# A change to a kernel

A Trainium2 kernel in raw Bass. Each change is traced through the code before it is run; then its result is given, and at the end why.

## The inputs

From the reference program:

~~~python
D_MODEL = 1024
BATCH = 1
SEQ = 1024
DEPTH = 1
PLE_DIM = 256
EPS = 1e-6
N_HEADS = 8
QK_NOPE = 64
QK_ROPE = 32
QK_HEAD = QK_NOPE + QK_ROPE
V_HEAD = 64
Q_LORA = 256
KV_LORA = 128
ROPE_THETA = 10000.0
Q_BLOCK = 128
ATTN_WIDTH = N_HEADS * V_HEAD
POOL_WINDOWS = (2, 4, 8, 16)
POOL_GROUPS = 4
POOL_WIDTH = 512
POOL_GROUP_DIM = POOL_WIDTH // POOL_GROUPS
N_EXPERTS = 32
TOP_K = 4
D_EXPERT = 1024
SWIGLU_ALPHA = 1.702
SWIGLU_LIMIT = 7.0
EXPERT_BLOCK = 128
IN_SPLITS = (Q_LORA, Q_LORA + KV_LORA, Q_LORA + KV_LORA + QK_ROPE,
             Q_LORA + KV_LORA + QK_ROPE + POOL_WIDTH)
IN_PROJ_WIDTH = Q_LORA + KV_LORA + QK_ROPE + POOL_WIDTH + 2 * D_MODEL
kernel_name = "hybrid_mla_pool_moe_ple_block"
~~~

The reference program's inputs, by name, type and shape:

~~~text
x: float32 [1, 1024, 1024]
p: float32 [1, 1, 1024, 256]
positions: int32 [1, 1024]
g_mix: float32 [1, 1024]
w_in: float32 [1, 1024, 2976]
g_q_lat: float32 [1, 256]
w_q_b: float32 [1, 256, 768]
g_kv_lat: float32 [1, 128]
w_kv_b: float32 [1, 128, 1024]
g_q_head: float32 [1, 96]
g_k_nope: float32 [1, 64]
g_k_rope: float32 [1, 32]
w_pool: float32 [1, 4, 128, 128]
pool_scale: float32 [1, 512]
w_attn_out: float32 [1, 512, 1024]
w_pool_out: float32 [1, 512, 1024]
w_o: float32 [1, 1024, 1024]
g_ffn: float32 [1, 1024]
w_router: float32 [1, 1024, 32]
b_router: float32 [1, 32]
w_gate_up: float32 [1, 32, 1024, 2048]
b_gate_up: float32 [1, 32, 2048]
w_down: float32 [1, 32, 1024, 1024]
b_down: float32 [1, 32, 1024]
g_ple: float32 [1, 1024]
w_ple_gate: float32 [1, 1024, 1024]
w_ple: float32 [1, 256, 1024]
~~~

## The kernel

This version passes the check below. Parts that the changes do not touch are left out, as marked.

~~~python
from contextlib import ExitStack
import numpy as np
import concourse.bass as bass
from concourse import mybir
ALU = mybir.AluOpType
ACT = mybir.ActivationFunctionType
AX = mybir.AxisListType
F32 = mybir.dt.float32
BF16 = mybir.dt.bfloat16
I32 = mybir.dt.int32
U32 = mybir.dt.uint32
P = 128
# ... lines 13 to 16 left out
TOP_K = 4
# ... lines 18 to 21 left out
WIDTH = WIDTHS[0]
# ... lines 23 to 50 left out
def build(nc, x, p, positions, g_mix, w_in, g_q_lat, w_q_b, g_kv_lat, w_kv_b, g_q_head, g_k_nope,
          g_k_rope, w_pool, pool_scale, w_attn_out, w_pool_out, w_o, g_ffn, w_router, b_router,
          w_gate_up, b_gate_up, w_down, b_down, g_ple, w_ple_gate, w_ple, out):
    S, D = x.shape[1:]
# ... lines 55 to 76 left out
    ROWS = S * TOP_K
# ... lines 78 to 84 left out
    y_dram = nc.dram_tensor("expert_rows", [S * TOP_K + WIDTH, D], F32).ap()
    item_dram = nc.dram_tensor("items", [ITEM_ROWS, ITEM_FIELDS], I32).ap()
    with ExitStack() as top:
# ... lines 88 to 106 left out
        def wait_value(eng, sem, value):
            if not isinstance(value, int):
                value = eng.to_reg(value)
                eng.wait_ge(always, 1)
            eng.wait_ge(sem, value)
# ... lines 112 to 142 left out
            def sem(n):
                if n not in sems:
                    sems[n] = ctx.enter_context(nc.semaphore(f"{name}_{n}"))
                return sems[n]
# ... lines 147 to 198 left out
        def exps(act, h, s):
            wait_value(act, att("maxes"), T * h + (s + 1))
            width = (s + 1) * P
            act.activation(prob[s % 2][:, 0:width], pairs[s % 2][:, 0:width], ACT.Exp, bias=negmax[s % 2], scale=SCALE,
                           accum_out=total[s % 2]).then_inc(att("exps"), 1)
        late_gate = top.enter_context(nc.semaphore("late_gate"))
        def front():
            ctx, sem = stage("front")
            PAD = POOL_WINDOWS[-1]
            with ctx:
# ... lines 209 to 258 left out
                with nc.Block() as block:
# ... lines 260 to 282 left out
                    def _(pool):
# ... lines 284 to 311 left out
                        def rotate(n, b):
                            wait_value(pool, sem("q_tmp"), n + 1)
                            gq = g_qh.unsqueeze(1)
                            pool.tensor_tensor(q_full[:, bass.ds(n, 1), :, 0:NOPE].rearrange("p o h d -> p (o h) d"),
# ... lines 316 to 319 left out
                            c_n = cc[:, bass.ds(n, 1), :].broadcast_to([P, H, ROPE])
                            s_n = sn[:, bass.ds(n, 1), :].broadcast_to([P, H, ROPE])
# ... lines 322 to 326 left out
                            pool.tensor_tensor(q_full[:, bass.ds(n, 1), :, NOPE:HD].rearrange("p o h d -> p (o h) d"),
                                               ra, rb, ALU.add)
                            wait_value(pool, sem("k_tmp"), n + 1)
                            pool.tensor_tensor(k_full[:, bass.ds(n, 1), :, 0:NOPE].rearrange("p o h d -> p (o h) d"),
                                               k_tmp, g_kn.unsqueeze(1).broadcast_to([P, H, NOPE]), ALU.mult).then_inc(sem("pk"), 1)
                            c_1 = cc[:, bass.ds(n, 1), :].rearrange("p o r -> p (o r)")
                            s_1 = sn[:, bass.ds(n, 1), :].rearrange("p o r -> p (o r)")
# ... lines 334 to 339 left out
                            pool.tensor_copy(k_full[:, bass.ds(n, 1), :, NOPE:HD].rearrange("p o h d -> p (o h) d"),
# ... lines 341 to 483 left out
                    def _(act):
# ... lines 485 to 490 left out
                        def scale(n):
# ... lines 492 to 495 left out
                            act.activation(rms[b], ms[b], ACT.Sqrt, bias=eps[:, :]).then_inc(sem("rms"), 1)
# ... lines 497 to 499 left out
                        def latent(n):
                            act.wait_ge(sem("lat_psum"), n + 1)
                            for j, (lo, hi) in enumerate(((0, QL), (QL, QL + KL), (QL + KL, LAT))):
                                act.activation(junk[:, lo:hi], BL[:, lo:hi], ACT.Square, scale=float(hi - lo) ** -0.5,
                                               accum_out=ms3[:, j:j + 1]).then_inc(sem("a_ms3"), 1)
                            act.wait_ge(sem("a_ms3"), 3 * n + 3)
                            act.activation(rms3, ms3, ACT.Sqrt, bias=eps[:, :]).then_inc(sem("rms3"), 1)
# ... lines 507 to 523 left out
                        def head_norms(n):
                            act.wait_ge(sem("msh"), 2 * n + 2)
                            act.activation(rmsh, msh, ACT.Sqrt, bias=eps[:, :]).then_inc(sem("rmsh"), 1)
# ... lines 527 to 589 left out
                    def _(dve):
# ... lines 591 to 672 left out
                        def windows(n):
# ... lines 674 to 680 left out
                            for j in range(G):
                                into, lo = sums[j % 2], 2 * shift - 1
                                dve.tensor_tensor(into[:, j:G, lo:TW], src[:, j:G, lo:TW], src[:, j:G, lo - shift:TW - shift],
# ... lines 684 to 729 left out
        def attend():
            sem = att
            with att_ctx as ctx:
# ... lines 733 to 739 left out
                with nc.Block() as block:
# ... lines 741 to 745 left out
                    def _(pool):
                        def fetch(h, b):
                            if not isinstance(h, int):
                                wait_value(pool, sem("qk_psum"), 4 * h - 4)
                            pool.tensor_copy(qst[b], q_full[:, :, bass.ds(h, 1), :].rearrange("p t o d -> p t (o d)"))
                            pool.tensor_copy(kst[b], k_full[:, :, bass.ds(h, 1), :].rearrange("p t o d -> p t (o d)")
# ... lines 752 to 754 left out
                            pool.tensor_copy(vst[b], v_full[:, :, bass.ds(h, 1), :].rearrange("p t o d -> p t (o d)")
# ... lines 756 to 821 left out
                    def _(act):
# ... lines 823 to 836 left out
                        def keep_out(h, b, pair):
                            wait_value(act, sem("o_psum"), h + 1)
                            rows = attnT[b * V:(b + 1) * V, bass.ds(pair, 1), :].rearrange("p o (q r c) -> p (o q) r c", r=2, c=P)
# ... lines 840 to 873 left out
        def merge():
            ctx, sem = stage("merge")
            with ctx:
# ... lines 877 to 889 left out
                with nc.Block() as block:
                    @block.sync
                    def _(sp):
                        def columns(lo, c):
                            if isinstance(c, int):
                                return slice(lo + c * P, lo + (c + 1) * P)
                            return bass.ds(c * P + lo, P)
# ... lines 897 to 1027 left out
                    def _(pool):
# ... lines 1029 to 1040 left out
                        def add(c):
                            for n in (0, 1):
                                wait_value(pool, sem("psum_read"), 2 * c + (n + 1))
                                pool.tensor_tensor(mT[:, bass.ds(c, 1), n * BANK:(n + 1) * BANK].rearrange("p o s -> p (o s)"),
# ... lines 1045 to 1063 left out
        def load_gate_up(eng, e, c):
            for w, at in ((wg, c * CW), (wu, FF + c * CW)):
                eng.dma_start(w[c], w_gate_up[bass.ds(e, 1)][:, :, at:at + CW].rearrange("o (k p) n -> p (o k) n", p=P)).then_inc(w_gu_here[c], 16)
        def load_down(eng, e):
            eng.dma_start(wd, w_down[bass.ds(e, 1)].rearrange("o (k p) n -> p (o k) n", p=P)).then_inc(w_dn_here, 16)
# ... lines 1069 to 1078 left out
        def gather_rows(pool, slot, i):
            pool.dma_start(idx_a, list_dram[bass.ds(slot, P), :]).then_inc(rows_listed, 16)
            for q in range(QUARTERS):
                pool.dma_start(idx_b[q * REST:(q + 1) * REST, :], list_dram[bass.ds(slot + P, REST), :]).then_inc(rows_listed, 16)
# ... lines 1083 to 1096 left out
        def route():
            ctx, sem = stage("route")
            with ctx:
# ... lines 1100 to 1122 left out
                with nc.Block() as block:
                    @block.sync
                    def _(sp):
# ... lines 1126 to 1129 left out
                        for n in range(T):
# ... lines 1131 to 1135 left out
                            sp.dma_start(x1_dram[n * P:(n + 1) * P, :], x1[b]).then_inc(sem("stored"), 16)
                            sp.dma_start(h2_dram[n * P:(n + 1) * P, :], h2[b]).then_inc(sem("stored"), 16)
                            sp.wait_ge(sem("stored"), 32 * n + 32)
# ... lines 1139 to 1142 left out
                    def _(pool):
# ... lines 1144 to 1160 left out
                        def fetch(n, b):
                            if not isinstance(n, int):
                                wait_value(pool, x1_psum, n - 1)
                            pool.tensor_copy(mts[b], mT[:, :, bass.ds(n * P, P)]).then_inc(fetched, 1)
                        def scatter(n, b, last=False):
                            pool.tensor_copy(tokb[b], tok[:, bass.ds(n, 1)]).then_inc(sem("tokb"), 1)
# ... lines 1167 to 1182 left out
                        pool.wait_ge(sem("stored"), 32 * T)
# ... lines 1184 to 1237 left out
                    def _(act):
                        def norm(n, b):
# ... lines 1240 to 1242 left out
                            act.activation(rms, ms, ACT.Sqrt, bias=eps[:, :]).then_inc(sem("rms"), 1)
# ... lines 1244 to 1257 left out
                    def _(dve):
# ... lines 1259 to 1288 left out
                        def choose(n, b, last=False):
# ... lines 1290 to 1299 left out
                            dve.tensor_copy(top_all[:, bass.ds(n, 1), :].rearrange("p o e -> p (o e)"), top8)
# ... lines 1301 to 1316 left out
                            dve.tensor_copy(slot_all[:, bass.ds(n, 1), :].rearrange("p o k -> p (o k)"), destf)
                            dve.tensor_copy(e_all[:, bass.ds(n, 1), :].rearrange("p o k -> p (o k)"), idxf)
# ... lines 1319 to 1347 left out
        def experts():
            ctx, sem = stage("ex")
            with ctx:
                y_a = view(arena_a, 2 * D, D)
# ... lines 1352 to 1356 left out
                bias = view(arena_m, 11 * WIDTH, 3 * K)
# ... lines 1358 to 1364 left out
                lo = view(arena_h, 6084, 1)
# ... lines 1366 to 1401 left out
                def field(eng, i, f, lo, hi):
                    where = i * ITEM_FIELDS + f
                    return eng.value_load(items[0:1, bass.ds(where, 1)], min_val=lo, max_val=hi)
                def first_narrow(eng):
                    return field(eng, 0, 3 + NARROW, NARROW + 2, E + S * TOP_K // WIDTH)
                def n_items(eng):
                    return field(eng, 0, 2 + len(WIDTHS), E, E + S * TOP_K // WIDTH)
                with nc.Block() as block:
                    @block.sync
                    def _(sp):
                        def load(i, is_narrow=False):
                            e = field(sp, i, 0, 0, E - 1)
# ... lines 1414 to 1418 left out
                            if is_narrow:
                                wait_value(sp, sem("y_kept"), 3 * i + 3)
                                sp.dma_start(bias_row, b_down[0][bass.ds(e, 1)].partition_broadcast(P).rearrange("p o d -> p (o d)")).then_inc(sem("bias_row"), 16)
# ... lines 1422 to 1443 left out
                    def _(pool):
# ... lines 1445 to 1452 left out
                        with pool.Fori(0, n) as i:
                            wait_value(pool, sem("x_psum"), 2 * i + 2)
                            gather_rows(pool, field(pool, i + 1, 1, 0, SLOTS - P), i + 1)
                        wait_value(pool, rows_here, 32 * n + 32)
                    @block.tensor
                    def _(pe):
                        def turn_x(i, rest):
                            wait_value(pe, rows_here, 32 * i + 32)
                            if not isinstance(i, int):
                                wait_value(pe, sem("y_kept"), 3 * i)
# ... lines 1463 to 1487 left out
                        def down(i, width, during=nothing):
# ... lines 1489 to 1504 left out
                            for d in range(2, K):
# ... lines 1506 to 1510 left out
                                if d == 5:
                                    wait_value(pe, sem("y_kept"), 3 * i + 4)
# ... lines 1513 to 1515 left out
                        def gate_up_rows(i, j):
# ... lines 1517 to 1525 left out
                            for c in range(CH):
# ... lines 1527 to 1532 left out
                                else:
                                    wait_value(pe, sem("y_kept"), 3 * i + 3)
# ... lines 1535 to 1552 left out
                            if c:
                                wait_value(pe, sem("up_b"), 4 * j + 2)
                            for bank, rows in ((YB, (gate_first, gate_last)), (banks[c], (up_first, up_last))):
                                for q in (0, 1):
                                    for u in (0, 1):
                                        m = pe.transpose(bank[:, (2 * q + u) * P:(2 * q + u + 1) * P], rows[u][:, q * P:(q + 1) * P], ident[:, :])
                            m.then_inc(sem("gates_psum"), 1)
                        def turn_x_rows(i, j):
                            wait_value(pe, rows_here, 32 * i + 32)
                            for half, bank in enumerate(x_bank):
                                if half:
                                    wait_value(pe, sem("gated"), 6 * j + 6)
                                for h in range(4):
                                    d = 4 * half + h
                                    m = pe.transpose(bank[:, h * P:(h + 1) * P], xg[:, d * P:(d + 1) * P], ident[:, :])
                                m.then_inc(sem("x_psum"), 1)
                        def down_rows(i):
                            def part(j, k):
                                return pe.matmul(DN[j][:, :], actT[:, k, 0:P], wd[:, k, halves[j]], start=(k == 0), stop=(k == KF - 1))
                            wait_value(pe, w_dn_here, 16 * i + 16)
                            for c in range(CH):
                                for j in (0, 1):
                                    for q in (0, 1):
                                        if j == 0:
                                            wait_value(pe, sem("act"), KF * i + (CT * c + 2 * q + 2))
                                        for k in (CT * c + q, CT * c + 2 + q):
                                            m = part(j, k)
                                    if c == CH - 1:
                                        m.then_inc(sem("dn_psum"), K // 2)
                        def turn_y(before, d, rest):
                            wait_value(pe, sem("yT"), before + 1)
                            at = slice((d % 4) * P, (d % 4 + 1) * P)
                            if rest and d % 4 == 3:
                                h = d // 4
                                pe.transpose(YB[:, h * P:(h + 1) * P], yR[:, 4 * h:4 * h + 4, :].rearrange("p k t -> p (k t)"), ident[:, :])
                            pe.transpose(YA[:, at], yT[:, d, :], ident[:, :]).then_inc(sem("y_psum"), 1)
                        def item(i, width):
                            gate_up(i, width)
                            turn_x(i + 1, width > P)
                            down(i, width)
                        bounds = []
                        def read_bound(step, in_down):
                            if in_down or step >= KF - 3:
                                j = len(bounds)
                                if j == 0:
                                    pe.wait_ge(sem("table"), 32)
                                bounds.append(field(pe, 0, 3 + j, j + 2, E + S * TOP_K // WIDTH))
                        pe.sem_inc(sem("gu_psum"), KF)
                        turn_x(0, True)
                        gate_up(0, WIDTH, read_bound)
                        turn_x(1, True)
                        down(0, WIDTH, read_bound)
                        n = bounds[-1]
                        for first, end, width in zip([1] + bounds[:-2], bounds[:-1], WIDTHS):
                            with pe.Fori(first, end) as i:
                                item(i, width)
                        turn_y(K * bounds[NARROW], K - 1, True)
                        with pe.Fori(0, n - bounds[NARROW]) as j:
                            i = row_item(bounds[NARROW], j)
                            gate_up_rows(i, j)
                            turn_x_rows(i + 1, j)
                            turn_gates(j, 1)
                            down_rows(i)
                        pe.wait_ge(sem("ple"), 64)
                        wait_value(pe, sem("xT_first"), 2 * n + 2)
                        wait_value(pe, sem("xT_last"), n + 1)
                        for q, bank in enumerate(p_bank):
                            half, k = q // 2, q % 2
                            for j in range(4):
                                m = pe.transpose(bank[:, j * P:(j + 1) * P], p_rows[:, 4 * half + j, k * P:(k + 1) * P], ident[:, :])
                            m.then_inc(sem("p_psum"), 1)
                        pe.wait_ge(sem("pT"), KP)
                        embed(pe, 0, (GU[0], GU[1]))
                    @block.scalar
                    def _(act):
                        def keep_x(i):
                            wait_value(act, sem("x_psum"), 2 * i + 1)
                            act.activation(xT[:, 0:4, 0:P], TX[:, :].rearrange("p (k t) -> p k t", t=P), ACT.Copy).then_inc(sem("xT_first"), 1)
                            if isinstance(i, int) and i == 0:
                                act.wait_ge(sem("x_psum"), 2)
# ... lines 1633 to 1638 stand in the diff
                                if c:
                                    wait_value(act, sem("sums"), 6 * j + 3)
                                act.activation(both, own_banks[c][0], ACT.Copy).then_inc(sem("first_kept"), 1)
                            def keep_first(c):
                                wait_value(act, sem("prod"), 12 * j + (6 * c + 3))
                                act.activation(gate_first, own_banks[c][0], ACT.Copy).then_inc(sem("first_kept"), 1)
                            def gates(c):
                                wait_value(act, sem("gates_psum"), 2 * j + (c + 1))
                                for q in (0, 1):
                                    for h in (0, 1):
                                        f = CT * c + 2 * h + q
                                        act.activation(gate_b[q][:, h * P:(h + 1) * P].rearrange("p (u t) -> p u t", u=2), gate_t[:, q, :, h, :],
                                                       ACT.Identity, bias=bias[:, f:f + 1]).then_inc(sem("gate_b"), 1)
                                    wait_value(act, sem("gate_b"), 8 * j + (4 * c + 2 * q + 2))
                                    act.activation(sig_b[q], gate_b[q], ACT.Sigmoid, scale=SWIGLU_ALPHA).then_inc(sem("sig_b"), 1)
                                    for h in (0, 1):
                                        f = KF + CT * c + 2 * h + q
# ... lines 1656 to 1665 stand in the diff
                            act.activation(xT[:, 0:4, 0:P], TX[:, :].rearrange("p (k t) -> p k t", t=P), ACT.Copy).then_inc(sem("xT_first"), 2)
# ... lines 1667 to 1676 stand in the diff
                                act.activation(sg[f % 2], gc[f % 2], ACT.Sigmoid, scale=SWIGLU_ALPHA).then_inc(sem("sg"), 1)
                            keep_x(i + 1)
                            wait_value(act, sem("stored"), 48 * i + 48)
                            for half in (0, 1):
                                wait_value(act, sem("y_psum"), K * i + (4 * half + 5))
                                at = slice(half * BANK, (half + 1) * BANK)
                                act.activation(y_a[:, at], YA[:, :], ACT.Copy).then_inc(sem("y_kept"), 1)
                            act.activation(y_b.rearrange("p h c -> p (h c)"), YB[:, 0:2 * P], ACT.Copy).then_inc(sem("y_kept"), 1)
                            row = 0 if isinstance(i, int) else field(act, i, 2, 0, ROWS)
                            wait_value(act, sem("y_kept"), 3 * i + 6)
                            act.dma_start(y_dram[bass.ds(row, P), :], y_a).then_inc(sem("stored"), 16)
                            for h in (0, 1):
                                to = y_dram[bass.ds(row + P, REST), h * BANK:(h + 1) * BANK]
                                act.dma_start(to.rearrange("r (j c) -> j r c", c=P), y_b[:, h, :]).then_inc(sem("stored"), 16)
                        act.wait_ge(sem("shifted"), 1)
                        act.activation(expo, expo, ACT.Exp).then_inc(sem("expo"), 1)
                        act.sem_inc(sem("stored"), 48)
                        act.sem_inc(sem("y_kept"), 3)
                        keep_x(0)
                        expert_item(0)
                        act.wait_ge(sem("table"), 32)
                        narrow, n = first_narrow(act), n_items(act)
                        with act.Fori(1, narrow) as i:
# ... lines 1700 to 1706 stand in the diff
                            wait_value(dve, sem("x_psum"), 2 * i + 2)
                            dve.tensor_copy(xT[:, 4:8, 0:P], x_bank[1][:, :].rearrange("p (k t) -> p k t", t=P)).then_inc(sem("xT_last"), 1)
                        done = [0]
                        def then(instruction):
                            instruction.then_inc(sem("chain"), 1)
                            done[0] += 1
                            dve.wait_ge(sem("chain"), done[0])
                        def item_table():
                            then(dve.tensor_tensor(cnt, base, start_e, ALU.subtract))
                            dve.tensor_copy(ranked, cnt)
                            dve.tensor_copy(mine, iota_e[:, :])
                            then(dve.tensor_scalar(nit, cnt, 0.0, 1.0, ALU.mult, ALU.add))
                            dve.tensor_scalar(ranked[:, 0:1], cnt[:, 0:1], float(S), None, ALU.add)
                            for j in range(1, (S + WIDTH - 1) // WIDTH):
                                then(dve.scalar_tensor_tensor(nit, cnt, float(j * WIDTH), nit, ALU.is_gt, ALU.add))
                            for j, w in enumerate(WIDTHS[1:]):
                                dve.tensor_scalar(wider[:, j, :], ranked, float(w), None, ALU.is_gt)
                            then(dve.tensor_scalar(wider[:, NW - 1, :], ranked, 0.0, 1.0, ALU.mult, ALU.add))
                            then(dve.tensor_reduce(cls, wider.rearrange("p w e -> p e w"), AX.X, ALU.add))
                            then(dve.scalar_tensor_tensor(key, cls, float(E), iota_e[:, :], ALU.mult, ALU.subtract))
                            dve.tensor_tensor(wider, wider, nit.unsqueeze(1).broadcast_to([P, NW, E]), ALU.mult)
                            then(dve.tensor_tensor(ahead, key.unsqueeze(1).broadcast_to([P, E, E]),
                                                   key.unsqueeze(2).broadcast_to([P, E, E]), ALU.is_gt))
                            dve.tensor_reduce(bounds, wider, AX.X, ALU.add)
                            dve.tensor_tensor(items_ahead, ahead, nit.unsqueeze(1).broadcast_to([P, E, E]), ALU.mult)
                            then(dve.tensor_tensor(ahead, ahead, cnt.unsqueeze(1).broadcast_to([P, E, E]), ALU.mult))
                            dve.tensor_reduce(first, items_ahead, AX.X, ALU.add)
                            then(dve.tensor_reduce(row_e, ahead, AX.X, ALU.add))
                            then(dve.tensor_scalar(chunk, first, part, -1.0, ALU.subtract, ALU.mult))
                            then(dve.tensor_tensor(oh, chunk, nit, ALU.is_lt))
                            then(dve.scalar_tensor_tensor(oh, chunk, 0.0, oh, ALU.is_ge, ALU.mult))
                            dve.tensor_scalar(fields[:, 3:4], bounds[:, 0:1], 2.0, None, ALU.max)
                            then(dve.tensor_tensor(of_item, of_expert, oh.unsqueeze(1).broadcast_to([P, 4, E]), ALU.mult))
                            then(dve.tensor_reduce(item, of_item, AX.X, ALU.add))
                            then(dve.tensor_scalar(lo, item[:, 1:2], float(WIDTH), None, ALU.mult))
                            dve.tensor_copy(fields[:, 0:1], item[:, 0:1])
                            dve.scalar_tensor_tensor(fields[:, 1:2], item[:, 0:1], float(S), lo, ALU.mult, ALU.add)
                            dve.tensor_tensor(fields[:, 2:3], item[:, 3:4], lo, ALU.add)
                            for j in range(1, NW):
                                then(dve.scalar_tensor_tensor(fields[:, 3 + j:4 + j], fields[:, 2 + j:3 + j], 1.0, bounds[:, j:j + 1],
                                                              ALU.add, ALU.max))
                            dve.tensor_copy(fields_i, fields).then_inc(sem("fields"), 1)
                        def gates_and_rows():
                            dve.wait_ge(sem("expo"), 1)
                            then(dve.tensor_reduce(esum, expo, AX.X, ALU.add))
                            then(dve.reciprocal(ersum, esum))
                            then(dve.tensor_tensor(gates_all[:, :, :], expo, ersum.unsqueeze(2).broadcast_to([P, T, TOP_K]), ALU.mult))
                            then(dve.tensor_tensor(shift_e, row_e, start_e, ALU.subtract))
                            then(dve.tensor_tensor(oh_all, iota_e[:, :].unsqueeze(1).broadcast_to([P, T * TOP_K, E]),
                                                   e_all.rearrange("p t k -> p (t k)").unsqueeze(2).broadcast_to([P, T * TOP_K, E]), ALU.is_equal))
                            then(dve.tensor_tensor(oh_all, oh_all, shift_e.unsqueeze(1).broadcast_to([P, T * TOP_K, E]), ALU.mult))
                            then(dve.tensor_reduce(row_all.rearrange("p t k -> p (t k)"), oh_all, AX.X, ALU.add))
                            then(dve.tensor_tensor(row_all, row_all, slot_all, ALU.add))
                            dve.tensor_copy(dest_all[:, :, :], row_all).then_inc(sem("dests"), 1)
                        def sum_x(i, j):
                            wait_value(dve, sem("xT_first"), 2 * i + 2)
                            wait_value(dve, sem("xT_last"), i + 1)
                            dve.tensor_tensor(sum1, x21, x22, ALU.add).then_inc(sem("x_sums"), 1)
                            dve.tensor_tensor(sum3, x11, x21, ALU.subtract).then_inc(sem("x_sums"), 1)
                            wait_value(dve, sem("x_sums"), 4 * j + 1)
                            dve.tensor_tensor(sum2, sum1, x11, ALU.subtract).then_inc(sem("x_sums"), 1)
                            wait_value(dve, sem("x_sums"), 4 * j + 3)
                            dve.tensor_tensor(sum4, x12, sum2, ALU.subtract).then_inc(sem("x_sums"), 1)
                        def rows_item(i, j):
                            def sum_w(c, first, last):
                                b11, b12, b21, b22 = quarters(c)
                                if first == 0:
                                    wait_value(dve, w_gu_here[c], 32 * i + 32)
                                    if c:
                                        wait_value(dve, sem("prod"), 12 * j + 4)
                                    dve.tensor_tensor(wsum, b12, b11, ALU.subtract).then_inc(sem("w_sums"), 1)
                                if first <= 1 < last:
                                    wait_value(dve, sem("w_sums"), 8 * j + (4 * c + 1))
                                    dve.tensor_tensor(b12, b22, b12, ALU.subtract).then_inc(sem("w_sums"), 1)
                                if first <= 2 < last:
                                    wait_value(dve, sem("prod"), 12 * j + (6 * c + 1))
                                    wait_value(dve, sem("w_sums"), 8 * j + (4 * c + 2))
                                    dve.tensor_tensor(b11, b12, b11, ALU.add).then_inc(sem("w_sums"), 1)
                                if last == 4:
                                    wait_value(dve, sem("prod"), 12 * j + (6 * c + 3))
                                    wait_value(dve, sem("w_sums"), 8 * j + (4 * c + 3))
                                    dve.tensor_tensor(b21, b21, b11, ALU.subtract).then_inc(sem("w_sums"), 1)
                            def sum_products(c):
                                _, p4, p3, p6, p5, p7 = own_banks[c]
                                wait_value(dve, sem("first_kept"), 4 * j + (2 * c + 1))
                                wait_value(dve, sem("prod"), 12 * j + (6 * c + 6))
                                dve.tensor_tensor(both, p6, both, ALU.add).then_inc(sem("sums"), 1)
                                if c:
                                    wait_value(dve, sem("gates_psum"), 2 * j + 1)
                                wait_value(dve, sem("sums"), 6 * j + (3 * c + 1))
                                dve.tensor_tensor(gate_last, p7, both, ALU.add).then_inc(sem("sums"), 1)
                                dve.tensor_tensor(up_first, p5, both, ALU.add).then_inc(sem("sums"), 1)
                                wait_value(dve, sem("sums"), 6 * j + (3 * c + 2))
                                dve.tensor_tensor(up_last, p5, gate_last, ALU.add).then_inc(sem("gated"), 1)
                                wait_value(dve, sem("sums"), 6 * j + (3 * c + 3))
                                dve.tensor_tensor(up_first, p3, up_first, ALU.add).then_inc(sem("gated"), 1)
                                wait_value(dve, sem("gu_psum"), KF * i + (CT * c + CT + KF))
                                wait_value(dve, sem("gated"), 6 * j + (3 * c + 1))
                                dve.tensor_tensor(gate_last, p4, gate_last, ALU.add).then_inc(sem("gated"), 1)
                            def swiglu(c, q):
                                done = 4 * c + 2 * q
                                wait_value(dve, sem("sig_b"), 4 * j + (2 * c + q + 1))
                                dve.tensor_tensor(gate_b[q], gate_b[q], sig_b[q], ALU.mult).then_inc(sem("gs_rows"), 1)
                                wait_value(dve, sem("up_b"), 4 * j + (2 * c + q + 1))
                                dve.tensor_scalar(up_b[q], up_b[q], 1.0 + SWIGLU_LIMIT, 1.0 - SWIGLU_LIMIT, ALU.min, ALU.max).then_inc(sem("gs_rows"), 1)
                                wait_value(dve, sem("gs_rows"), 8 * j + (done + 2))
# ... lines 1813 to 1823 stand in the diff
                            swiglu(0, 0)
                            swiglu(0, 1)
                            sum_products(1)
                            sum_x(i + 1, j + 1)
# ... lines 1828 to 1834 stand in the diff
                            wait_value(dve, sem("y_kept"), 3 * i + 6)
                        def expert_item(i):
                            e = 0 if isinstance(i, int) else field(dve, i, 0, 0, E - 1)
                            dve.tensor_copy(bias[:, 0:KF], bias_gu[:, bass.ds(e * (2 * KF), KF)])
                            dve.tensor_scalar(bias[:, KF:2 * KF], bias_gu[:, bass.ds(e * (2 * KF) + KF, KF)], 1.0, None, ALU.add)
                            dve.tensor_copy(bias[:, 2 * KF:2 * KF + K], bias_dn[:, bass.ds(e * K, K)]).then_inc(sem("bias"), 1)
                            wait_value(dve, sem("bias"), i + 1)
                            def swiglu(f):
                                wait_value(dve, sem("sg"), KF * i + (f + 1))
                                dve.tensor_tensor(gs[f % 2], gc[f % 2], sg[f % 2], ALU.mult).then_inc(sem("gs"), 1)
                                wait_value(dve, sem("gs"), KF * i + (f + 1))
                                dve.scalar_tensor_tensor(actT[:, f, :], uc[f % 3], 1.0 - SWIGLU_LIMIT, gs[f % 2], ALU.max, ALU.mult).then_inc(sem("act"), 1)
                            for f in range(KF):
                                wait_value(dve, sem("gu_psum"), KF * i + (f + 1 + KF))
                                bank = GU[f % 3]
                                dve.tensor_scalar(gc[f % 2], bank[:, 0:WIDTH], bias[:, f:f + 1], SWIGLU_LIMIT, ALU.add, ALU.min).then_inc(sem("gc"), 1)
                                dve.tensor_scalar(uc[f % 3], bank[:, WIDTH:2 * WIDTH], bias[:, KF + f:KF + f + 1], 1.0 + SWIGLU_LIMIT,
                                                  ALU.add, ALU.min).then_inc(sem("gu_read"), 1)
                                if f:
                                    swiglu(f - 1)
                            swiglu(KF - 1)
                            keep_x(i + 1)
                            for d in range(K):
                                wait_value(dve, sem("dn_psum"), K * i + (d + 1))
                                if d == 0:
                                    wait_value(dve, sem("y_psum"), K * i + 1)
                                dve.tensor_scalar(yR[:, d, :], DN[d % 2][:, P:WIDTH], bias[:, 2 * KF + d:2 * KF + d + 1], None, ALU.add)
                                dve.tensor_scalar(yT[:, d, :], DN[d % 2][:, 0:P], bias[:, 2 * KF + d:2 * KF + d + 1], None, ALU.add
                                                  ).then_inc(sem("yT"), 1)
                            wait_value(dve, sem("yT"), K * i + (K + 1))
                        dve.memset(yR[:, :, :], 0.0)
                        dve.memset(yT[:, :, :], 0.0).then_inc(sem("yT"), 1)
                        dve.tensor_tensor(expo, top_all[:, :, 0:TOP_K], top_all[:, :, 0:1].broadcast_to([P, T, TOP_K]),
                                          ALU.subtract).then_inc(sem("shifted"), 1)
                        item_table()
                        expert_item(0)
                        gates_and_rows()
                        dve.wait_ge(sem("table"), 32)
                        narrow, n = first_narrow(dve), n_items(dve)
                        with dve.Fori(1, narrow) as i:
                            expert_item(i)
                        wait_value(dve, sem("y_psum"), K * narrow + 1)
                        sum_x(narrow, 0)
                        with dve.Fori(0, n - narrow) as j:
                            rows_item(row_item(narrow, j), j)
                        for q, bank in enumerate(p_bank):
                            half, k = q // 2, q % 2
                            dve.wait_ge(sem("p_psum"), q + 1)
                            dve.tensor_copy(pT[:, k, half * BANK:(half + 1) * BANK], bank[:, :]).then_inc(sem("pT"), 1)
        def combine():
            ctx, sem = stage("comb")
            with ctx:
                w_gate = view(arena_h, 0, K, D)
                yg = [[view(arena_w, D * (4 * b + j), D) for j in range(TOP_K)] for b in (0, 1)]
                x1, xn, outt, xnT_flat = ([view(arena_w, D * (8 + 2 * j + b), D) for b in (0, 1)] for j in range(4))
                x2 = [view(arena_w, D * (16 + b), D) for b in range(3)]
                sig, junk = view(arena_w, D * 19, D), view(arena_m, 0, D)
                dst = [view(arena_w, D * 20 + 4 * b, TOP_K).bitcast(I32) for b in (0, 1)]
                gts = [view(arena_w, D * 20 + 8 + 4 * b, TOP_K) for b in (0, 1)]
                ms, rms, rstd = (view(arena_w, D * 20 + 16 + j, 1) for j in range(3))
                TB = banks[2:4]
                gate_banks = (banks[4:6], banks[6:8])
                emb_banks = [banks[at:at + 2] for at in (0, 4, 6, 0, 4, 6, 0, 6)]
                halves = [slice(j * BANK, (j + 1) * BANK) for j in (0, 1)]
                def pieces(n):
                    if n < T - 1:
                        return halves
                    return [halves[0], slice(BANK, BANK + BANK // 2), slice(BANK + BANK // 2, D)]
                def gate_into(n, j, part):
                    bank = gate_banks[n % 2][j] if j < 2 else gate_banks[(n + 1) % 2][0]
                    return bank[:, 0:part.stop - part.start]
                xnT = [view(arena_w, D * (14 + b), K, P) for b in (0, 1)]
                with nc.Block() as block:
                    @block.sync
                    def _(sp):
                        def load(n):
                            if n >= 2:
                                sp.wait_ge(sem("summed"), n - 1)
                            sp.dma_start(x1[n % 2], x1_dram[n * P:(n + 1) * P, :]).then_inc(sem(f"x{n % 2}"), 16)
                        load(0)
# ... lines 1915 to 1917 left out
                        for n in range(T):
                            if n + 3 < T:
                                load(n + 3)
                            for j, part in enumerate(pieces(n)):
                                sp.wait_ge(sem("out"), 2 * n + j + 1)
                                sp.dma_start(out2d[n * P:(n + 1) * P, part], outt[n % 2][:, part]).then_inc(sem(f"stored{n % 2}"), 16)
# ... lines 1924 to 1926 left out
                    def _(pool):
                        for n in range(T):
# ... lines 1929 to 1934 left out
                            for j in range(TOP_K):
                                pool.indirect_dma_start(yg[b][j], None, y_dram[0:ROWS, :], bass.IndirectOffsetOnAxis(dst[b][:, j:j + 1], 0)
                                                        ).then_inc(sem(f"y{b}_{j}"), 16)
                    @block.vector
                    def _(dve):
# ... lines 1940 to 1959 left out
                        def finish(n):
# ... lines 1961 to 1963 left out
                            if n >= 2:
                                dve.wait_ge(sem(f"stored{b}"), 32 * (n // 2))
# ... lines 1966 to 1984 left out
                    def _(act):
                        def norm(n):
# ... lines 1987 to 1991 left out
                            act.activation(rms, ms, ACT.Sqrt, bias=eps[:, :]).then_inc(sem("rms"), 1)
# ... lines 1993 to 2086 left out
~~~

## The check

Each version is built for the chip and then run in the instruction-level simulator with its race detector on. The run must end, and the outputs must be finite and agree with the reference within bounds. A version can fail by a data race, a semaphore race, a deadlock, NaN or inf, wrong values, a read of memory that it has not written, or a refusal by the build. The simulator fills memory that was never written with NaN and refuses most reads of bytes that still belong to an earlier tile.

## Change 1, to the kernel above

~~~diff
--- before.py
+++ after.py
@@ -1633,6 +1633,12 @@
                                 act.activation(xT[:, 4:8, 0:P], x_bank[1][:, :].rearrange("p (k t) -> p k t", t=P), ACT.Copy).then_inc(sem("xT_last"), 1)
                             act.activation(xT[:, :, P:WIDTH].rearrange("p (j h) r -> p h j r", h=2),
                                            x_rest[:, 0:2 * P].rearrange("p (h j r) -> p h j r", h=2, r=REST), ACT.Copy).then_inc(sem("xT_first"), 1)
+                        def store_rows(i):
+                            row = field(act, i, 2, 0, ROWS)
+                            wait_value(act, sem("y_kept"), 3 * i + 6)
+                            wait_value(act, sem("stored"), 48 * i + 96)
+                            for lo, hi in ((0, 48), (48, 96), (96, P)):
+                                act.dma_start(y_dram[bass.ds(row + lo, hi - lo), :], y_a[lo:hi, :]).then_inc(sem("stored"), 16)
                         def rows_item(i, j):
                             def keep_sum(c):
                                 wait_value(act, sem("prod"), 12 * j + (6 * c + 1))
@@ -1656,10 +1662,11 @@
                                         m = act.activation(up_b[q][:, h * P:(h + 1) * P].rearrange("p (u t) -> p u t", u=2), up_t[c][:, q, :, h, :],
                                                            ACT.Identity, bias=bias[:, f:f + 1])
                                     m.then_inc(sem("up_b"), 1)
-                            wait_value(act, sem("bias"), i + 1)
                             keep_sum(0)
+                            store_rows(i - 1)
                             keep_first(0)
                             keep_sum(1)
+                            wait_value(act, sem("bias"), i + 1)
                             gates(0)
                             keep_first(1)
                             wait_value(act, sem("x_psum"), 2 * i + 3)
@@ -1667,10 +1674,6 @@
                             wait_value(act, sem("x_psum"), 2 * i + 4)
                             act.activation(xT[:, 4:8, 0:P], YA[:, :].rearrange("p (k t) -> p k t", t=P), ACT.Copy).then_inc(sem("xT_last"), 1)
                             gates(1)
-                            row = field(act, i, 2, 0, ROWS)
-                            wait_value(act, sem("y_kept"), 3 * i + 6)
-                            for lo, hi in ((0, 48), (48, 96), (96, P)):
-                                act.dma_start(y_dram[bass.ds(row + lo, hi - lo), :], y_a[lo:hi, :]).then_inc(sem("stored"), 16)
                         def expert_item(i):
                             for f in range(KF):
                                 wait_value(act, sem("gc"), KF * i + (f + 1))
@@ -1700,7 +1703,8 @@
                             expert_item(i)
                         with act.Fori(0, n - narrow) as j:
                             rows_item(row_item(narrow, j), j)
-                        wait_value(act, sem("stored"), 48 * n + 48)
+                        store_rows(n - 1)
+                        wait_value(act, sem("stored"), 48 * n + 96)
                     @block.vector
                     def _(dve):
                         def keep_x(i):
@@ -1813,11 +1817,10 @@
                                 to = actT[:, CT * c:CT * c + CT, 0:P].rearrange("p (h j) t -> p j h t", h=2)[:, q]
                                 dve.scalar_tensor_tensor(to, gate_b[q].rearrange("p (h t) -> p h t", h=2), GATED_LIMIT,
                                                          up_b[q].rearrange("p (h t) -> p h t", h=2), ALU.min, ALU.mult).then_inc(sem("act"), 2)
+                            sum_w(0, 0, 4)
                             e = field(dve, i, 0, 0, E - 1)
-                            sum_w(0, 0, 2)
                             dve.tensor_copy(bias[:, 0:KF], bias_gu[:, bass.ds(e * (2 * KF), KF)])
                             dve.tensor_scalar(bias[:, KF:2 * KF], bias_gu[:, bass.ds(e * (2 * KF) + KF, KF)], 1.0, None, ALU.add).then_inc(sem("bias"), 1)
-                            sum_w(0, 2, 4)
                             sum_w(1, 0, 1)
                             sum_products(0)
                             sum_w(1, 1, 4)
@@ -1828,7 +1831,7 @@
                             swiglu(1, 0)
                             swiglu(1, 1)
                             wait_value(dve, sem("bias_row"), 16 * i + 16)
-                            wait_value(dve, sem("stored"), 48 * i + 48)
+                            wait_value(dve, sem("stored"), 48 * i + 96)
                             for half in (0, 1):
                                 wait_value(dve, sem("dn_psum"), K * i + K // 2 * (half + 1))
                                 dve.tensor_tensor(y_a[:, halves[half]], DN[half][:, :], bias_row[:, halves[half]], ALU.add).then_inc(sem("y_kept"), 1 + half)
~~~

### Trace

1. Hunks in order.
   - Act gains `store_rows(i)`: it reads an item field, waits `y_kept` 3i+6 and `stored` 48i+96, then issues three DMAs from `y_a` to `y_dram` (+48 on `stored`).
   - Act `rows_item`: the `bias` wait moves below `keep_sum(1)`, and `store_rows(i - 1)` goes after `keep_sum(0)`.
   - The store at the item's end is removed.
   - After the act loop come `store_rows(n - 1)` and a wait for 48n+96.
   - DVE `sum_w(0, 0, 4)` now runs whole before `bias` is rewritten.
   - DVE waits `stored` 48i+96 before writing `y_a`.

2. Count at the hand-over. `act.sem_inc(sem("stored"), 48)` starts the count, and expert item i waits 48i+48 and adds 48. With narrow = 10, items 0 to 9 give 48+480 = 528. The first rows item, i=10, calls `store_rows(9)`, which waits 48·9+96 = 528: reached. `y_kept` starts at 3 and gains 3 per item, so it is 33, and the wait is 3·9+6 = 33: reached. `stored` becomes 576.

3. Item 9 is thereby stored a second time. Does `y_a` still hold it? Its last writers were the two Copies in `expert_item(9)`, counted in `y_kept`. The next writer is DVE in item 10, behind `wait_value(dve, sem("stored"), 48 * i + 96)` = 576, so the repeat has finished reading. The destination is the same `row`, same 128 rows, same bytes; rows from `row + P` are untouched. No later item has stored yet, so nothing newer is overwritten, and the wait for 528 separates the two writes to DRAM. Harmless.

4. Middle trip, i=11. `store_rows(10)` waits `y_kept` 36 and `stored` 576, then takes it to 624. DVE of item 10 wrote both halves with increments 1 and 2 (33 to 36). DVE of item 11 waits 48·11+96 = 624. Adjacent stores overlap in surplus rows of `y_dram`; each store waits for the full count of all earlier ones, as the Trainium skill's DMA page requires (only the full increment means landed). No partial count of another in-flight store can meet these waits.

5. Last trip, n=32. After item 31 `stored` is 48·31+96 = 1584. `store_rows(31)` waits 1584 and `y_kept` 99, reaching 1632; the final wait is 48·32+96 = 1632. Every item is stored.

6. Can the delayed store close a cycle? DVE's `y_kept` for i-1 needs `stored` 48i+48, supplied by `store_rows(i - 2)` inside act's item i-1. Act reaches that call after only `keep_sum(0)`, which needs `prod` 12j+1. SP's `bias_row` load waits `y_kept` 3i+3, the previous item's DVE writes, which do not await the delayed store of those rows. No cycle on the printed lines.

7. Does DVE now block before `bias`? `sum_w(0, 0, 4)` waits `prod` 12j+1 and 12j+3. The third product may need `first_kept` from `keep_sum(0)`; PE's line is left out. `keep_sum(0)` and `store_rows` no longer sit behind `bias`. `keep_sum(1)` waits `sums` 6j+3 from `sum_products(0)`, which DVE reaches after `bias`, without act's bias wait. So the cycle that would have arisen is removed by the moved wait.

8. Did the old bias wait protect `both` or `gate_first`? `both` is read last in `sum_products(1)`; `up_first` follows `sums` 3c+3 and increments `gated`. PE's `turn_x_rows` waits `gated` 6j+6 before later products, and act waits `prod`. `gate_first` is read by PE transposes earlier in PE order, and the transposed result is consumed before `act` releases `down_rows`. At j=0, expert reads by DVE are behind `act` and `dn_psum` chains. Whether these views alias something else is in left-out lines.

9. Bias data: `gates(0)` is the first reader in an item and follows `wait_value(act, sem("bias"), i + 1)`. DVE rewrites it after previous `up_b` waits in `swiglu(1, 1)`, which cover act's last reads.

10. Legality: `field(act, i - 1, ...)` has i at least narrow, and narrow is at least `NARROW + 2`, so the index stays nonnegative; `n - 1` is at least E-1. DMA shapes are the old ones (48, 48, 32 rows). `row_item`'s body is left out, though `i + 1` is already used on its result.

11. Forecast: no fault found. The riskiest access is the repeated store from `y_a` at the first rows item, closed by DVE's wait for 48i+96 and by the `stored` wait in `store_rows`. It should pass.

Verdict before the run: it passes the check (chance of passing: 86 in 100).

### Result

The version passed the check.

## Why change 1 passed

A near version deadlocked:

~~~text
DeadlockException: Deadlock detected!
simulate(): machine quiescent with 37 timeline(s) still parked — deadlock:
  Core 0: PE waits for ACT, ACT waits for DVE, DVE waits for PE.
  The program has branches, so an instruction said to be still to come may never run.
  Core 0: PE is stuck at I-8408 (Matmult, kernel.py:1520): ex_first_kept (Sem254) is 0 and must be >= 1. ACT I-8868 (Activation, kernel.py:1647) would add 1, but comes 2 instructions after I-10838, where ACT is stuck; 3 more instructions would add t
~~~

From that version to this one:

~~~diff
--- before.py
+++ after.py
@@ -1663,9 +1663,9 @@
                                                            ACT.Identity, bias=bias[:, f:f + 1])
                                     m.then_inc(sem("up_b"), 1)
-                            wait_value(act, sem("bias"), i + 1)
                             keep_sum(0)
                             store_rows(i - 1)
                             keep_first(0)
                             keep_sum(1)
+                            wait_value(act, sem("bias"), i + 1)
                             gates(0)
                             keep_first(1)
~~~

The fragile point is the start of a rows item. DVE now runs `sum_w(0, 0, 4)` before it rewrites and signals `bias`. Its `last == 4` branch waits for `prod` at 12j+3.

In the near version ACT still waited for `bias` i+1 before `keep_sum(0)`. The message has PE stuck with `ex_first_kept` at 0, needing 1. The ACT activation that would add it, I-8868, sits 2 instructions after the stuck I-10838. That fits `keep_sum(0)`'s Copy behind its `prod` wait, behind the `bias` wait. The message names only "ACT waits for DVE, DVE waits for PE". DVE's stuck instruction is likely that `prod` wait at 3, since the first signal on `bias` in the item follows it.

Here `wait_value(act, sem("bias"), i + 1)` stands after `keep_sum(1)`. So `keep_sum(0)` can signal without DVE's `bias`. `keep_sum(1)` needs `sums` 6j+3, which DVE reaches after `bias`. The first reader, `gates(0)`, still follows the wait.

The late store also holds: with narrow = 10, `store_rows(9)` finds `stored` at 528 and `y_kept` at 33, exactly its waits. DVE overwrites `y_a` only at `stored` 48i+96. The deciding rule, that a queue blocked at a wait cannot reach a later increment, comes from the code and the message. The chip is not run.

The trace in hindsight. Step 7 decided it: it named the cycle through `first_kept`, `bias` and `prod` that the near version then showed. Steps 2 to 5 recount correctly: 528 and 33 at the hand-over, 1584 and 99 at the last store, 1632 at the end.



Step 7 guessed that the third product may need `first_kept`, as PE's line is left out; the message confirms that a PE Matmult waits for it. Step 8 left the view overlaps open, and the pass settles them only for the simulated run. It also omitted the plainest guard for `gate_first`: `gates(1)` waits `gates_psum` 2j+2 before the next item. Step 10 rested on the unseen `row_item`.

To carry over. When work is moved ahead of a signal on one engine, list what that work waits for, and check that no engine supplying it waits first for the delayed signal; here the waiting engine's wait was moved down to just before its first reader.
